# A change to a kernel

A Trainium2 kernel in Tile for eight cores. Each change is traced through the code before it is run; then its result is given, and at the end why.

## The inputs

From the reference program:

~~~python
D_MODEL = 1024
BATCH = 1
SEQ = 512
DEPTH = 2
N_MIXERS = 2
N_HEADS = 16
A_LATENT = 128
A_VHEAD = 64
IDX_HEADS = 8
IDX_DIM = 64
TOPK_MAX = 256
Q_BLOCK = 128
B_KV_HEADS = 2
B_HEAD_DIM = 64
WINDOW = 128
D_FF = ((8 * D_MODEL + 3 * 256 - 1) // (3 * 256)) * 256
REL_BUCKETS = 32
REL_MAX_DIST = 128
EPS = 1e-6
A_SIZES = [N_HEADS * A_LATENT, A_LATENT, IDX_HEADS * IDX_DIM, IDX_DIM, IDX_HEADS]
A_IN = sum(A_SIZES)
B_SIZES = [N_HEADS * B_HEAD_DIM, B_KV_HEADS * B_HEAD_DIM, B_KV_HEADS * B_HEAD_DIM]
B_IN = sum(B_SIZES)
N_A_LAYERS = (DEPTH + 1) // 2
N_B_LAYERS = DEPTH // 2
kernel_name = "hybrid_dsa_swa_sink_t5bias_swiglu"
_drawn_inputs = setup_float32
def setup_float32(seed: int = 0) -> dict:
    key = jax.random.key(0)
    ks = jax.random.split(key, 20)
    f = jnp.float32
    def w(k, shape, fan_in):
        return jax.random.normal(k, shape, f) * (fan_in ** -0.5)
    def gain(k, shape):
        return 1.0 + 0.02 * jax.random.normal(k, shape, f)
    return {
        "x": jax.random.normal(ks[0], (BATCH, SEQ, D_MODEL), f),
        "rel_bias": 0.5 * jax.random.normal(ks[1], (REL_BUCKETS, N_HEADS), f),
        "attn_norm": gain(ks[2], (DEPTH, D_MODEL)),
        "ffn_norm": gain(ks[3], (DEPTH, D_MODEL)),
        "final_norm": gain(ks[4], (D_MODEL,)),
        "a_w_in": w(ks[5], (N_A_LAYERS, D_MODEL, A_IN), D_MODEL),
        "a_latent_norm": gain(ks[6], (N_A_LAYERS, A_LATENT)),
        "a_w_uv": w(ks[7], (N_A_LAYERS, N_HEADS, A_LATENT, A_VHEAD), A_LATENT),
        "a_w_out": w(ks[8], (N_A_LAYERS, N_HEADS * A_VHEAD, D_MODEL), N_HEADS * A_VHEAD),
        "b_w_in": w(ks[9], (N_B_LAYERS, D_MODEL, B_IN), D_MODEL),
        "b_b_in": 0.02 * jax.random.normal(ks[10], (N_B_LAYERS, B_IN), f),
        "b_sinks": 0.5 * jax.random.normal(ks[11], (N_B_LAYERS, N_HEADS), f),
        "b_w_out": w(ks[12], (N_B_LAYERS, N_HEADS * B_HEAD_DIM, D_MODEL), N_HEADS * B_HEAD_DIM),
        "b_b_out": 0.02 * jax.random.normal(ks[13], (N_B_LAYERS, D_MODEL), f),
        "ffn_w_gate_up": w(ks[14], (DEPTH, D_MODEL, 2 * D_FF), D_MODEL),
        "ffn_w_down": w(ks[15], (DEPTH, D_FF, D_MODEL), D_FF),
    }
def setup_float32(seed=0):
    import zlib
    import numpy as np
    out = dict(_drawn_inputs(seed))
    spreads = {}
    factors = {'ffn_norm': 2.842,
     'final_norm': 8.289,
     'a_latent_norm': 6.796,
     'b_b_in': 21.914,
     'b_sinks': 31.51,
     'b_b_out': 18.451}
    for name, (base, spread) in spreads.items():
        noise = np.random.default_rng([zlib.crc32(name.encode()), seed]).standard_normal(out[name].shape)
        drawn = base * np.exp(spread * noise) if base else spread * noise
        out[name] = __import__('jax').numpy.asarray(drawn.astype(out[name].dtype))
    for name, factor in factors.items():
        out[name] = (out[name] * factor).astype(out[name].dtype)
    return out
def setup_inputs():
    return {k: jnp.asarray(v).astype(jnp.bfloat16) for k, v in setup_float32(0).items()}
~~~

## The kernel

This version passes the check below.

~~~python
import ml_dtypes
import numpy as np
import concourse.bass as bass
from concourse import mybir
G8 = [list(range(8))]
BF = mybir.dt.bfloat16
F32 = mybir.dt.float32
AF = mybir.ActivationFunctionType
ALU = mybir.AluOpType
AX = mybir.AxisListType
NEG = -1e30
DFF_C = 352
EPS = 1e-6
ALL = ("core_a", "core_b", "hbm")
def input_shard_spec():
    return {
        "rel_bias": (None, ALL),
        "a_w_uv": (None, ALL, None, None),
        "a_w_out": (None, ALL, None),
        "b_sinks": (None, ALL),
        "b_w_out": (None, ALL, None),
        "ffn_w_down": (None, ALL, None),
    }
def _bucket(n):
    n = np.maximum(n, 0)
    nf = np.maximum(n, 16).astype(np.float32)
    large = 16 + (np.log(nf / np.float32(16)) / np.float32(np.log(8.0)) * np.float32(16)).astype(np.int32)
    large = np.minimum(large, 31)
    return np.where(n < 16, n, large)
def _consts():
    c = {}
    p = np.arange(128)
    eye = np.eye(128, dtype=np.float32)
    c["eyes"] = np.concatenate([eye, eye[127 - (8 * (p % 16) + p // 16)].T], axis=1).astype(ml_dtypes.bfloat16)
    z = np.zeros((128, 16 + 128), np.float32)
    z[p, p % 16] = 1.0
    z[2 * ((p % 64) // 16) + p // 64, 16 + p] = 1.0
    c["sel"] = z
    for name, m, w0, blocks in (("cm1", 48, 128, {1: 0}), ("cm2", 64, 256, {2: 0, 3: 1})):
        cm = np.full((8, m, w0), NEG, np.float32)
        for core in range(8):
            for blk, x in blocks.items():
                w = 64 * (blk + 1)
                for hf in range(2):
                    for t in range(16):
                        tok = 128 * blk + 8 * t + core
                        s = hf * w + np.arange(w)
                        s = s // 128 * 128 + 8 * (s % 16) + s % 128 // 16
                        cm[core, 16 * (hf * 2 + x) + t, :w] = np.where(s <= tok, -1e-25 * s, NEG)
        c[name] = cm
    oh = np.zeros((33, 768), np.float32)
    x = np.arange(384)
    rel = 255 - x
    b = _bucket(rel)
    oh[b, x] = 1.0
    oh[31, :384] -= 1.0
    oh[32, :384] = (rel < 0)
    oh[b, 384 + x] += 1.0
    oh[32, 384:] = (rel < 0) | (rel >= 128)
    c["oh"] = oh.astype(ml_dtypes.bfloat16)
    return c
class Plan:
    LAT = 0.16
    def __init__(self, slots):
        self.eng = {}
        self.done = {}
        self.slots = {k: [0.0] * n for k, n in slots.items()}
        self.run_list = []
        self.fill = None
        self.slack = 0.02
    def add(self, gen, at=0.0, prio=None, first=None):
        self.run_list.append([gen, first, at, prio or (lambda: (0, 0))])
    def _start(self, rq):
        t = rq["at"]
        for d in rq["deps"]:
            if isinstance(d, str):
                if d not in self.done:
                    return None
                d = self.done[d]
            t = max(t, d)
        ready = t
        for tag in set(rq["alloc"]):
            n = rq["alloc"].count(tag)
            s = sorted(v for v in self.slots[tag] if v is not None)
            if len(s) < n:
                return None
            t = max(t, s[n - 1])
        for e in rq["eng"]:
            t = max(t, self.eng.get(e, 0.0))
        rq["pick"] = None
        if rq["alt"]:
            rq["pick"] = min((max(t, self.eng.get(e, 0.0)) + d + rq["bias"].get(e, 0.0), e) for e, d in rq["alt"].items())[1]
            t = max(t, self.eng.get(rq["pick"], 0.0))
        return t, ready
    def _step(self, item, token):
        try:
            item[1] = item[0].send(token)
            item[1]["at"] = item[2]
        except StopIteration:
            self.run_list.remove(item)
    def go(self):
        for it in list(self.run_list):
            if it[1] is None:
                self._step(it, None)
            else:
                it[1]["at"] = it[2]
        while self.run_list:
            cands = []
            for it in self.run_list:
                s = self._start(it[1])
                if s is not None:
                    cands.append((s[0], s[1], it))
            lim = min(c[0] for c in cands) + self.slack
            t, _, it = min((c for c in cands if c[0] <= lim), key=lambda c: (c[2][3](), c[0], c[1]))
            rq = it[1]
            end = t
            if rq["pick"]:
                rq["eng"] = {rq["pick"]: rq["alt"][rq["pick"]]}
            if "PE" in rq["eng"] and self.fill:
                self.fill(t - self.eng.get("PE", 0.0))
            for e, d in rq["eng"].items():
                self.eng[e] = t + d
                end = max(end, t + d)
            if rq["dma"]:
                end = max(t + 0.55, self.eng.get("dma", 0.0)) + rq["dma"]
                self.eng["dma"] = end
                end += 0.3
            for tag in rq["alloc"]:
                s = self.slots[tag]
                k = min((v, k) for k, v in enumerate(s) if v is not None)[1]
                s[k] = None
                rq["held"].append((tag, k))
            for h in rq["free"]:
                for tag, k in h:
                    self.slots[tag][k] = end + self.LAT
            token = end + self.LAT
            if rq["sets"]:
                self.done[rq["sets"]] = token
            self._step(it, token)
def rq(eng, deps=(), alloc=(), held=None, free=(), sets=None, dma=0.0, alt=None, bias=None):
    return dict(eng=eng, deps=deps, alloc=list(alloc), held=[] if held is None else held, free=free, sets=sets, dma=dma, alt=alt, bias=bias or {})
def mm(n, cols=128):
    return n * max(0.035, 0.062 * cols / 128)
def act(cols):
    return (cols + 130) / 1200.0
def dve(cols):
    return (cols + 65) / 960.0
def kernel(tc, ins, outs):
    nc = tc.nc
    ins = {k: v[:] for k, v in ins.items()}
    pid = nc.partition_id()
    C = _consts()
    d_eyes = nc.inline_tensor(C["eyes"], name="c_eyes")
    d_sel = nc.inline_tensor(C["sel"], name="c_sel")
    d_cm1 = nc.inline_tensor(C["cm1"], name="c_cm1")
    d_cm2 = nc.inline_tensor(C["cm2"], name="c_cm2")
    d_oh = nc.inline_tensor(C["oh"], name="c_oh")
    line = nc.dram_tensor("bias_line", [2, 768], BF)
    with tc.sbuf_pool(name="w", bufs=1) as wp, tc.sbuf_pool(name="s", bufs=1) as sp, \
            tc.psum_pool(name="pbig", bufs=1) as pbig, tc.psum_pool(name="pfl", bufs=1) as pfl, tc.manual_schedule():
        def big(slot, shape, dt=F32):
            if isinstance(slot, tuple):
                slot = slot[1]
            return pbig.tile(shape, dt, name=f"big{slot}", tag=f"b{slot}")
        zf = sp.tile([128, 512], BF, name="zf")
        nc.vector.memset(zf[:], 0.0)
        flt = pfl.tile([128, 512], F32, name="flt")
        def keep_warm(n):
            for _ in range(n):
                nc.tensor.matmul(flt[:], lhsT=zf[:, 0:128], rhs=zf[:], start=True, stop=True)
        fpool = tc.sbuf_pool(name="f", bufs=1)
        fp = fpool.__enter__()
        nc.scalar.preload_act_table_set("natural_log_exp_and_others")
        kvh = pid // 4
        xrow = fp.tile([64, 1024], BF, name="xrow")
        xv = ins["x"][0].rearrange("(j r) d -> r j d", r=8)
        eyes = sp.tile([128, 256], BF, name="eyes")
        vec = fp.tile([16, 128], BF, name="vec")
        win = ins["a_w_in"][0].rearrange("(k p) f -> p k f", p=128)
        w_ki = fp.tile([128, 8, 72], BF, name="w_ki")
        w_qi = [fp.tile([128, 2, 640], BF, name=f"w_qi{c}") for c in range(4)]
        rbx = fp.tile([33, 2], BF, name="rbx")
        oh = fp.tile([33, 768], BF, name="oh")
        self_ = sp.tile([128, 144], F32, name="self")
        latg = fp.tile([64, 128], BF, name="latg")
        cm1 = sp.tile([48, 128], F32, name="cm1")
        cm2 = sp.tile([64, 256], F32, name="cm2")
        w_q = wp.tile([128, 8, 256], BF, name="w_q")
        def load_qi(e, c):
            e.dma_start(out=w_qi[c][:], in_=win[:, 2 * c:2 * c + 2, 2048:2688])
        nc.gpsimd.dma_start(out=vec[:], in_=ins["attn_norm"].rearrange("l (k p) -> (l k) p", p=128))
        nc.gpsimd.dma_start(out=rbx[0:32, :], in_=ins["rel_bias"])
        nc.gpsimd.dma_start(out=oh[:], in_=d_oh[:])
        nc.scalar.dma_start(out=eyes[:], in_=d_eyes[:])
        nc.scalar.dma_start(out=w_ki[:], in_=win[:, :, 2688:2760])
        nc.sync.dma_start(out=xrow[:], in_=xv[bass.ds(pid, 1)].rearrange("o j d -> (o j) d"))
        load_qi(nc.sync, 0)
        load_qi(nc.sync, 1)
        load_qi(nc.sync, 2)
        load_qi(nc.sync, 3)
        nc.gpsimd.dma_start(out=self_[:], in_=d_sel[:])
        nc.gpsimd.dma_start(out=latg[:], in_=ins["a_latent_norm"].to_broadcast([64, 128]))
        ident = eyes[:, 0:128]
        anti = eyes[:, 128:256]
        nc.vector.memset(rbx[32:33, :], NEG)
        ones = sp.tile([128, 128], BF, name="ones")
        nc.vector.memset(ones[:], 1.0)
        epsc = sp.tile([128, 1], F32, name="epsc")
        nc.vector.memset(epsc[:], EPS)
        vec2 = sp.tile([35, 128], BF, name="vec2")
        w_uv = wp.tile([128, 2, 64], BF, name="w_uv")
        w_ao = wp.tile([128, 1024], BF, name="w_ao")
        w_bq = wp.tile([128, 8, 128], BF, name="w_bq")
        w_bkv = wp.tile([128, 8, 128], BF, name="w_bkv")
        sinkb = sp.tile([128, 2], BF, name="sinkb")
        w_bo = wp.tile([128, 1024], BF, name="w_bo")
        w_gu = [wp.tile([128, 8, 2, 384], BF, name=f"w_gu{l}") for l in range(2)]
        w_dn = [wp.tile([128, 3, 1024], BF, name=f"w_dn{l}") for l in range(2)]
        bwin = ins["b_w_in"][0].rearrange("(k p) f -> p k f", p=128)
        kx = sp.tile([128, 8, 64], F32, name="kx")
        kvx = sp.tile([128, 4, 128], BF, name="kvx")
        kvtx = sp.tile([128, 8, 64], BF, name="kvtx")
        hx = sp.tile([128, 8, 8, 64], BF, name="hx")
        mx1 = sp.tile([128, 3, 128], BF, name="mx1")
        mx2 = sp.tile([128, 4, 256], BF, name="mx2")
        rsx = [[sp.tile([128, 8, 8, 16], BF, name=f"rsx{s}_{b}") for b in range(4)] for s in range(4)]
        agx = [[sp.tile([128, 8, 8, 16], BF, name=f"agx{s}_{b}") for b in range(4)] for s in range(3)]
        ox = sp.tile([128, 4, 1024], BF, name="ox")
        outsx = [kx[:], kvx[:], kvtx[:], hx[:], mx1[:], mx2[:], ox[:]] + [t[:] for r in rsx for t in r] + [t[:] for r in agx for t in r]
        NS = 6 + 16 + 12 + 4
        with tc.collective(replica_groups=G8, shared_outs=outsx, sems=NS) as cc:
            slot = [0]
            def send(dst, src, acq=None, **kw):
                s = cc.sems[slot[0]]
                slot[0] += 1
                inc = cc.remote_dma_broadcast_einops(dst, src, remote_sem=s, **kw)
                cc.wait_inc(s, inc, acquire=[dst if acq is None else acq])
            qbd = fp.tile([128, 3, 2, 4, 16], F32, name="qbd")
            nc.vector.memset(qbd[:], 0.0)
            selw = fp.tile([128, 3, 208], F32, name="selw")
            nc.vector.memset(selw[:], 0.0)
            nc.gpsimd.memset(vec2[:], 0.0)
            for l in range(2):
                nc.gpsimd.memset(w_gu[l][:, :, :, 352:384], 0.0)
            keep_warm(7)
            gps = big(2, [128, 16], BF)
            nc.tensor.transpose(gps[:], vec[:], ident[0:16, 0:16])
            gA = sp.tile([128, 16], F32, name="gA")
            nc.vector.tensor_copy(gA[:], gps[:])
            xps = [big(i, [128, 4, 64], BF) for i in range(2)]
            for k in range(8):
                nc.tensor.transpose(xps[k // 4][:, k % 4, :], xrow[:, 128 * k:128 * k + 128], ident[0:64, 0:64])
            keep_warm(1)
            xg0 = fp.tile([128, 8, 64], F32, name="xg0")
            sq0 = fp.tile([128, 8, 64], BF, name="sq0")
            hh = fp.tile([128, 8, 64], BF, name="hh")
            hl = fp.tile([128, 8, 64], BF, name="hl")
            x0 = fp.tile([128, 8, 64], F32, name="x0")
            hv = [slice(0, 4), slice(4, 8)]
            for i in range(2):
                nc.scalar.activation(sq0[:, hv[i]], xps[i][:], AF.Square)
                nc.vector.tensor_tensor(out=xg0[:, hv[i]], in0=xps[i][:], in1=gA[:, hv[i]].unsqueeze(2).to_broadcast([128, 4, 64]), op=ALU.mult)
            rs0 = fp.tile([128, 64], F32, name="rs0")
            for i in range(2):
                nc.scalar.copy(hh[:, hv[i]], xg0[:, hv[i]])
                nc.vector.tensor_tensor(out=hl[:, hv[i]], in0=xg0[:, hv[i]], in1=hh[:, hv[i]], op=ALU.subtract)
            sm0 = big(2, [128, 512])
            ss0 = sm0[:, 0:64]
            for k in range(8):
                nc.tensor.matmul(ss0, lhsT=ones[:], rhs=sq0[:, k, :], start=(k == 0), stop=(k == 7))
            def rstd(out, ss, d):
                nc.scalar.activation(out, ss, AF.Ln, scale=1.0 / d, bias=epsc[0:ss.shape[0], 0:1])
                nc.scalar.activation(out, out, AF.Exp, scale=-0.5)
            rstd(rs0[:], ss0, 1024)
            kps = big(3, [72, 64])
            keep_warm(1)
            for i, h in enumerate((hh, hl)):
                for k in range(8):
                    nc.tensor.matmul(kps[:], lhsT=w_ki[:, k, :], rhs=h[:, k, :], start=(k == 0 and i == 0), stop=(k == 7 and i == 1))
            ki = fp.tile([128, 64], F32, name="ki")
            wT = fp.tile([8, 48], F32, name="wT")
            nc.vector.tensor_tensor(out=ki[0:64, :], in0=kps[0:64, :], in1=rs0[0:64, :], op=ALU.mult)
            gki = nc.vector.tensor_tensor(out=ki[64:128, :], in0=kps[0:64, :], in1=rs0[0:64, :], op=ALU.mult)
            send(kx[:], ki[:], repeat="R p f -> S p R f")
            h0 = fp.tile([128, 8, 64], BF, name="h0")
            gh0 = nc.vector.tensor_tensor(out=h0[:], in0=xg0[:], in1=rs0[:].unsqueeze(1).to_broadcast([128, 8, 64]), op=ALU.mult)
            send(hx[:], h0[:], repeat="R p k t -> S p R k t")
            nc.scalar.copy(wT[:], kps[64:72, 16:64])
            for i in range(2):
                nc.scalar.copy(x0[:, hv[i]], xps[i][:])
            nc.sync.dma_start(out=cm1[:], in_=d_cm1[bass.ds(pid, 1)].rearrange("o p f -> (o p) f"))
            def after(dma, g):
                tc.add_manual_dep(dma.ins, g.ins.name, mybir.DependencyInfo(mybir.DependencyClass.Sync, mybir.DependencyReason.DATA), reason="order the loads")
            after(nc.sync.dma_start(out=w_q[:], in_=win[:, :, bass.ds(pid * 256, 256)]), gh0)
            nc.sync.dma_start(out=cm2[:], in_=d_cm2[bass.ds(pid, 1)].rearrange("o p f -> (o p) f"))
            qps = [big(4, [128, 48])[:], big(2, [128, 48])[:], big(5, [128, 48])[:], big(6, [128, 48])[:]]
            for c in (0, 1, 2, 3):
                for i, h in enumerate((hh, hl)):
                    for k in range(2):
                        st, en = (c == 0 and k == 0 and i == 0), (c == 3 and k == 1 and i == 1)
                        for f in range(4):
                            nc.tensor.matmul(qps[f], lhsT=w_qi[c][:, k, 128 + 128 * f:256 + 128 * f], rhs=h[:, 2 * c + k, 16:64], start=st, stop=en)
                if c == 2:
                    wps2 = big(3, [128, 3, 16])
                    nc.tensor.matmul(wps2[:].rearrange("p g t -> p (g t)"), lhsT=self_[0:8, 16:144], rhs=wT[:], start=True, stop=True)
                    wtmp = fp.tile([128, 3, 16], F32, name="wtmp")
                    nc.vector.tensor_tensor(out=wtmp[:], in0=wps2[:], in1=self_[:, 0:16].unsqueeze(1).to_broadcast([128, 3, 16]), op=ALU.mult)
                    nc.gpsimd.tensor_copy(selw[:, :, 96:112], wtmp[:])
                if c < 2:
                    keep_warm(1)
            for f in range(4):
                for par in range(2):
                    pp = slice(64 * par, 64 * par + 64)
                    e = nc.vector.tensor_copy if f < 2 else nc.scalar.copy
                    e(qbd[pp, :, par, f, :], qps[f][pp, :].rearrange("p (g t) -> p g t", g=3))
            cps = big(4, [64, 128])
            for k in range(8):
                nc.tensor.matmul(cps[:], lhsT=h0[:, k, :], rhs=w_qi[k // 2][:, k % 2, 0:128], start=(k == 0), stop=(k == 7))
            lsb = fp.tile([2, 768], BF, name="lsb")
            lps = [big(v, [2, 384]) for v in range(2)]
            for v in range(2):
                nc.tensor.matmul(lps[v][:], lhsT=rbx[:], rhs=oh[:, 384 * v:384 * v + 384], start=True, stop=True)
            nc.scalar.copy(lsb[:, 0:384], lps[0][:])
            nc.scalar.copy(lsb[:, 384:768], lps[1][:])
            nc.sync.dma_start(out=line[:], in_=lsb[:])
            hk = sp.tile([128, 2, 2, 256], BF, name="hk")
            hank = [hk[:, 0], hk[:, 1]]
            for v in range(2):
                base = line[0:1, 384 * v:384 * v + 256]
                nc.sync.dma_start(out=hk[:, v], in_=bass.AP(base.tensor, base.offset, [[1, 128], [768, 2], [1, 256]]))
            sc1 = sp.tile([48, 128], F32, name="sc1")
            sc2 = sp.tile([64, 256], F32, name="sc2")
            rw = [fp.tile([128, 128 * (g + 2)], F32, name=f"rw{g}") for g in range(3)]
            fin = [None, None]
            def dots(bk, g, c0, n, eng):
                dps = big(bk, [128, 512])
                nb = n // 128
                nc.tensor.matmul(dps[:, 0:n].rearrange("p (b r t) -> p b r t", r=8, t=16), lhsT=qbd[:, g].rearrange("p a j t -> p (a j t)"),
                                 rhs=kx[:].rearrange("p r (b t) -> p b r t", b=4)[:, c0 // 128:c0 // 128 + nb], start=True, stop=True)
                if eng:
                    nc.scalar.activation(rw[g][:, c0:c0 + n], dps[:, 0:n], AF.Relu)
                else:
                    nc.vector.tensor_scalar(out=rw[g][:, c0:c0 + n], in0=dps[:, 0:n], scalar1=0.0, scalar2=None, op0=ALU.max)
            def headsum(sps, m, gs, xs):
                last = (gs[-1], 1)
                for g in gs:
                    n = 64 * (g + 2)
                    for hf_ in range(2):
                        x = xs[g] + hf_ * 2
                        nc.tensor.matmul(sps[:, 0:n], lhsT=selw[:, g, 96 - 16 * x:96 - 16 * x + m], rhs=rw[g][:, hf_ * n:hf_ * n + n], start=(g == gs[0] and hf_ == 0), stop=((g, hf_) == last))
            def topk(key, sc, m, w, rows, dst, nx):
                half = m - rows
                cost = (w + 66) / 960.0
                wk = [sp.tile([m, w], F32, name=f"wk{key}{i}") for i in range(2)]
                srt = sp.tile([m, 128], F32, name=f"srt{key}")
                cur = sc
                t = 0.0
                for it in range(16):
                    t = yield rq({"DVE": cost}, [t])
                    nc.vector.max(out=srt[:, 8 * it:8 * it + 8], in_=cur[:])
                    if it < 15:
                        t = yield rq({"DVE": cost}, [t])
                        nxt = wk[it % 2]
                        nc.vector.match_replace(out=nxt[:], in_to_replace=srt[:, 8 * it:8 * it + 8], in_values=cur[:], imm_value=-3e38)
                        cur = nxt
                t = yield rq({"DVE": 0.14}, [t])
                srt2 = sp.tile([rows, 128], F32, name=f"srt2{key}")
                nc.vector.tensor_copy(srt2[:], srt[half:m, :])
                t = yield rq({"DVE": 0.2}, [t])
                mrg = sp.tile([rows, 128], F32, name=f"mrg{key}")
                nc.vector.tensor_tensor(out=mrg[:], in0=srt[0:rows, :], in1=srt2[:, ::-1], op=ALU.max)
                t = yield rq({"DVE": 0.2}, [t])
                nc.vector.tensor_reduce(out=thr[key][0:rows, :], in_=mrg[:], axis=AX.X, op=ALU.min)
                t = yield rq({"DVE": 0.07}, [t])
                nc.vector.tensor_copy(thr[key][half:m, :], thr[key][0:rows, :])
                t = yield rq({"DVE": (w / 2 + 66) / 960.0}, [t])
                msk = sp.tile([m, w], BF, name=f"msk{key}")
                nc.vector.tensor_scalar(out=msk[:], in0=sc[:], scalar1=thr[key][:, 0:1], scalar2=NEG, op0=ALU.is_lt, op1=ALU.mult)
                t = yield rq({"Pool": 0.1}, [t], dma=0.2 * nx, sets=f"mask{key}")
                send(dst[:], msk[:], repeat="R (x t) f -> S (R t) x f", sizes={"x": nx, "t": 16})
            thr = {1: sp.tile([48, 1], F32, name="thr1"), 2: sp.tile([64, 1], F32, name="thr2")}
            nc.gpsimd.memset(thr[1][:], 0.0)
            tk1 = topk(1, sc1, 48, 128, 16, mx1, 3)
            tk2 = topk(2, sc2, 64, 256, 32, mx2, 4)
            tk1_rq = tk1.send(None)
            dots(5, 0, 0, 128, 1)
            dots(6, 0, 128, 128, 0)
            dots(1, 2, 0, 256, 1)
            csq = fp.tile([64, 128], F32, name="csq")
            css = fp.tile([64, 1], F32, name="css")
            nc.scalar.activation(csq[:], cps[:], AF.Square, accum_out=css[:])
            crs = fp.tile([64, 1], F32, name="crs")
            rstd(crs[:], css[:], 128)
            sps1 = big(0, [48, 128])
            headsum(sps1, 48, (0,), {0: 0})
            nc.vector.tensor_tensor(out=sc1[:], in0=sps1[:], in1=cm1[:], op=ALU.add)
            tk1_rq = tk1.send(0.0)
            kv = fp.tile([64, 128], BF, name="kv")
            nc.vector.scalar_tensor_tensor(out=kv[:], in0=cps[:], scalar=crs[:, 0:1], in1=latg[:], op0=ALU.mult, op1=ALU.mult)
            dots(5, 2, 256, 256, 1)
            kvps = big(3, [128, 64], BF)
            nc.tensor.transpose(kvps[:], kv[:], ident[0:64, 0:64])
            kvt = fp.tile([128, 64], BF, name="kvt")
            gkv = nc.scalar.copy(kvt[:], kvps[:])
            send(kvtx[:], kvt[:], repeat="R p f -> S p R f")
            send(kvx[:], kv[:], repeat="R (b t) f -> S (R t) b f", sizes={"b": 4, "t": 16})
            dots(6, 1, 0, 384, 1)
            for _ in range(8):
                tk1_rq = tk1.send(0.0)
            sps2 = big(2, [64, 256])
            headsum(sps2, 64, (2, 1), {1: 0, 2: 1})
            xT = []
            for b in range(4):
                t = sp.tile([128, 8, 16], F32, name=f"xT{b}")
                nc.gpsimd.tensor_copy(t[:], x0[:, :, 16 * b:16 * b + 16])
                xT.append(t)
            kvT = sp.tile([128, 512], BF, name="kvT")
            nc.gpsimd.tensor_copy(kvT[:].rearrange("p (b r t) -> p b r t", r=8, t=16), kvtx[:].rearrange("p r (b t) -> p b r t", b=4))
            fpool.__exit__(None, None, None)
            rpool = tc.sbuf_pool(name="r", bufs=4, reuse_waits="tile")
            rp = rpool.__enter__()
            rpool3 = tc.sbuf_pool(name="r3", bufs=3, reuse_waits="tile")
            rp3 = rpool3.__enter__()
            qB, kB, vB = {}, {}, {}
            for b in range(4):
                qB[b] = sp.tile([128, 2, 128], BF, name=f"qB{b}")
                nc.gpsimd.memset(qB[b][:], 0.0)
            nc.vector.tensor_tensor(out=sc2[:], in0=sps2[:], in1=cm2[:], op=ALU.add)
            P = Plan({"big": 7})
            credit = [0.0]
            def fill(gap):
                credit[0] += max(gap, 0.0) * 0.58 / 0.263
                n = int(min(credit[0], gap / 0.28))
                credit[0] -= n
                keep_warm(n)
            P.fill = fill
            inflight = [gkv]
            def gated(out, in_, after=None):
                dma = nc.sync.dma_start(out=out, in_=in_)
                g = inflight[-2] if len(inflight) > 1 else inflight[0]
                if after is None:
                    g = gkv
                else:
                    inflight.append(dma)
                tc.add_manual_dep(dma.ins, g.ins.name, mybir.DependencyInfo(mybir.DependencyClass.Sync, mybir.DependencyReason.DATA), reason="pace the weight loads")
            def loads():
                def ffn_parts(l):
                    gv = ins["ffn_w_gate_up"][l].rearrange("(k p) f -> p k f", p=128)
                    for j in range(2):
                        for k in range(0, 8, 4):
                            yield w_gu[l][:, k:k + 4, j, 0:352], gv[:, k:k + 4, bass.ds(pid * 352 + j * 2816, 352)]
                    yield w_dn[l][:, 0:1], ins["ffn_w_down"][l, 0:128].rearrange("(j p) d -> p j d", p=128)
                    yield w_dn[l][:, 1:2], ins["ffn_w_down"][l, 128:256].rearrange("(j p) d -> p j d", p=128)
                    yield w_dn[l][0:96, 2], ins["ffn_w_down"][l, 256:352]
                yield rq({"SP": 0.1})
                smalls = [(vec2[0:16, :], ins["ffn_norm"].rearrange("l (k p) -> (l k) p", p=128)),
                          (vec2[16:24, :], ins["final_norm"].rearrange("(k p) -> k p", p=128)),
                          (vec2[24:32, :], ins["b_b_out"][0].rearrange("(k p) -> k p", p=128)),
                          (vec2[32:33, :], ins["b_b_in"][:, bass.ds(pid * 128, 128)]),
                          (vec2[33:34, 0:64], ins["b_b_in"][:, bass.ds(kvh * 64 + 1024, 64)]),
                          (vec2[34:35, 64:128], ins["b_b_in"][:, bass.ds(kvh * 64 + 1152, 64)]),
                          (sinkb[:], ins["b_sinks"].to_broadcast([128, 2])),
                          (w_uv[:], ins["a_w_uv"][0].rearrange("h r d -> r h d")), (w_ao[:], ins["a_w_out"][0])]
                parts = list(ffn_parts(0))
                for o, i in parts[0:2]:
                    gated(o, i, 1)
                for o, i in smalls:
                    gated(o, i)
                parts = parts[2:]
                parts += [(w_bq[:], bwin[:, :, bass.ds(pid * 128, 128)]), (w_bkv[:, :, 0:64], bwin[:, :, bass.ds(kvh * 64 + 1024, 64)]),
                          (w_bkv[:, :, 64:128], bwin[:, :, bass.ds(kvh * 64 + 1152, 64)]), (w_bo[:], ins["b_w_out"][0])]
                parts += list(ffn_parts(1))
                t = 4.0
                for n, (o, i) in enumerate(parts):
                    t = yield rq({"SP": 1.5}, [t])
                    gated(o, i, 1)
            gB = sp.tile([128, 35], F32, name="gB")
            bqs = sp.tile([128, 1], F32, name="bqs")
            def small_gains():
                h = []
                t = yield rq({"PE": 0.1}, [3.0], alloc=["big"], held=h)
                ps = big(h[0], [128, 36], BF)
                nc.tensor.transpose(ps[:, 0:35], vec2[:], ident[0:35, 0:35])
                t = yield rq({"DVE": 0.25}, [t], free=[h], sets="gB")
                nc.vector.tensor_copy(gB[:], ps[:, 0:35])
                nc.vector.tensor_scalar(out=bqs[:], in0=gB[:, 32:33], scalar1=0.125, scalar2=None, op0=ALU.mult)
            def gain(i):
                return gA[:, 8 * i:8 * i + 8] if i < 2 else gB[:, 8 * i - 16:8 * i - 8]
            def either(n, deps, **kw):
                return rq({}, deps, alt={"ACT": act(n), "DVE": dve(n)}, **kw)
            def copy(r, out, in_):
                (nc.scalar.copy if r["pick"] == "ACT" else nc.vector.tensor_copy)(out, in_)
            def scatter(stage, b, yps, t, dn):
                a = rp.tile([128, 8, 8, 16], BF, name="a2a", tag="a2a")
                tt = [0, 0]
                for hf in range(2):
                    r = either(512, [t[hf]], free=[dn[hf:hf + 1]])
                    tt[hf] = yield r
                    copy(r, a[:, 4 * hf:4 * hf + 4], yps[hf][:])
                t = yield rq({"Pool": 0.1}, tt, dma=0.73)
                send(rsx[stage][b][:], a[:], rearrange="R p S d t -> S p R d t")
                return t
            def residual(stage, b, t, gidx, bias):
                if bias:
                    yield rq({"Pool": 0.3}, ["gB"])
                    nc.gpsimd.tensor_tensor(out=xT[b][:], in0=xT[b][:], in1=gain(5).unsqueeze(2).to_broadcast([128, 8, 16]), op=ALU.add)
                h = []
                r = rq({}, [t], alloc=["big"], held=h, alt={"PE": mm(8), "DVE": 1.25}, bias={"DVE": 0.5})
                t = yield r
                ps = big(h[0], [128, 256])
                part = rsx[stage][b]
                if r["pick"] == "PE":
                    acc = ps[:, 0:128].rearrange("p (k t) -> p k t", k=8)
                    for c in range(8):
                        nc.tensor.matmul(acc, lhsT=ident, rhs=part[:, c], start=(c == 0), stop=(c == 7))
                else:
                    acc_t = rp.tile([128, 8, 16], F32, name="acc", tag="acc")
                    acc = acc_t[:]
                    nc.vector.tensor_reduce(out=acc, in_=part[:].rearrange("p r k t -> p k t r"), axis=AX.X, op=ALU.add)
                t = yield rq({"DVE": 0.2}, [t])
                x = sp.tile([128, 8, 16], F32, name=f"x{stage}_{b}")
                nc.vector.tensor_tensor(out=x[:], in0=acc, in1=xT[b][:], op=ALU.add)
                xT[b] = x
                t1 = yield rq({"ACT": 0.2}, [t])
                sq = rp.tile([128, 8, 16], BF, name="sq", tag="sq")
                nc.scalar.activation(sq[:], x[:], AF.Square)
                t2 = yield rq({"Pool": 0.35}, [t, "gB"])
                xg = rp.tile([128, 8, 16], F32, name="xg", tag="xg")
                nc.gpsimd.tensor_tensor(out=xg[:], in0=x[:], in1=gain(gidx).unsqueeze(2).to_broadcast([128, 8, 16]), op=ALU.mult)
                t = yield rq({"PE": mm(1)}, [t1])
                nc.tensor.matmul(ps[:, 128:256], lhsT=ones[:], rhs=sq[:].rearrange("p k t -> p (k t)"), start=True, stop=True)
                t = yield rq({"DVE": 0.2}, [t], free=[h])
                ss = rp.tile([128, 16], F32, name="ss", tag="ss")
                nc.vector.tensor_reduce(out=ss[:], in_=ps[:, 128:256].rearrange("p (k t) -> p t k", k=8), axis=AX.X, op=ALU.add)
                t = yield rq({"ACT": 0.4}, [t])
                rs = rp.tile([128, 16], F32, name="rs", tag="rs")
                rstd(rs[:], ss[:], 1024)
                r = rq({}, [t, t2], alt={"DVE": 0.2, "Pool": 0.36})
                t = yield r
                hb = rp.tile([128, 8, 16], BF, name="hb", tag="hb")
                (nc.vector if r["pick"] == "DVE" else nc.gpsimd).tensor_tensor(out=hb[:], in0=xg[:], in1=rs[:].unsqueeze(1).to_broadcast([128, 8, 16]), op=ALU.mult)
                return hb, t
            def gather(stage, b, hb, t):
                t = yield rq({"Pool": 0.1}, [t], dma=0.73)
                send(agx[stage][b][:], hb[:], repeat="R p k t -> S p R k t")
                return t
            def softmax(lg, cols, t, cs):
                nm = rp.tile([128, 2], F32, name="nm", tag="nm")
                sm = rp.tile([128, 2], F32, name="sm_", tag="sm_")
                rc = rp.tile([128, 2], F32, name="rc", tag="rc")
                pr = [rp3.tile([128, 520], BF, name=f"pr{h}", tag=f"pr{h}") for h in range(2)]
                dg = [rp3.tile([128, 128], BF, name=f"dg{h}", tag=f"dg{h}") for h in range(2)]
                pt = [rp3.tile([128, 4, 128], BF, name=f"pt{h}", tag=f"pt{h}") for h in range(2)]
                n = cols.stop - cols.start
                tm, te, td, tt, tv = [0, 0], [0, 0], [0, 0], [0, 0], [0, 0]
                for h in range(2):
                    tm[h] = yield rq({"DVE": dve(n)}, [t[h]])
                    nc.vector.tensor_reduce(out=nm[:, h:h + 1], in_=lg[h][:, cols], axis=AX.X, op=ALU.max, negate=True)
                for h in range(2):
                    te[h] = yield rq({"ACT": act(n) + 0.1}, [tm[h]])
                    nc.scalar.activation(pr[h][:, cols], lg[h][:, cols], AF.Exp, bias=nm[:, h:h + 1], accum_out=sm[:, h:h + 1])
                for h in range(2):
                    td[h] = yield rq({"DVE": 0.08}, [te[h]])
                    nc.vector.reciprocal(rc[:, h:h + 1], sm[:, h:h + 1])
                    r = rq({}, [td[h]], alt={"DVE": 0.17, "ACT": 0.2})
                    td[h] = yield r
                    if r["pick"] == "ACT":
                        nc.scalar.activation(dg[h][:], ident, AF.Copy, scale=rc[:, h:h + 1])
                    else:
                        nc.vector.tensor_scalar(out=dg[h][:], in0=ident, scalar1=rc[:, h:h + 1], scalar2=None, op0=ALU.mult)
                    tt[h] = yield rq({"PE": mm(len(cs))}, [td[h]])
                    for i, c in enumerate(cs):
                        nc.tensor.matmul(lg[h][:, 128 * i:128 * i + 128], lhsT=pr[h][:, c:c + 128], rhs=dg[h][:], start=True, stop=True)
                m = len(cs)
                for h in range(2):
                    src = lg[h][:, 0:128 * m].rearrange("p (c t) -> p c t", c=m)
                    r = either(128 * m, [tt[h]])
                    tv[h] = yield r
                    copy(r, pt[h][:, 0:m], src)
                return pt, tv
            def spread(ap):
                return ap.rearrange("p (x t r) -> p x r t", r=8, t=16)
            def attn_a(b):
                nk = b + 1
                n = 128 * nk
                hq = []
                t = yield rq({"PE": mm(16)}, [2.2 * b], alloc=["big"], held=hq)
                qp = big(hq[0], [128, 2, 128])
                for h in range(2):
                    for k in range(8):
                        nc.tensor.matmul(qp[:, h, :].rearrange("p (r t) -> p r t", r=8), lhsT=w_q[:, k, 128 * h:128 * h + 128],
                                         rhs=hx[:, :, k, 16 * b:16 * b + 16], start=(k == 0), stop=(k == 7))
                t = yield rq({"ACT": act(256)}, [t], free=[hq])
                qT = sp.tile([128, 2, 128], BF, name=f"qT{b}")
                nc.scalar.mul(qT[:], qp[:], 128.0 ** -0.5)
                hl_ = []
                tl = [0, 0]
                lg = []
                lo = max(0, n - 256)
                tl[0] = yield rq({"PE": mm(2, n) + mm(1, 256)}, [t, "hank"] + ([f"mask{min(b, 2)}"] if b else []), alloc=["big", "big"], held=hl_)
                for h in range(2):
                    if h:
                        tl[1] = yield rq({"PE": mm(2, n) + mm(1, 256)}, [])
                    lg.append(big(hl_[h], [128, 512]))
                    nc.tensor.matmul(lg[h][:, 0:n], lhsT=qT[:, h, :], rhs=kvT[:, 0:n], start=True, stop=False)
                    nc.tensor.matmul(lg[h][:, lo:n].rearrange("p (x r t) -> p x r t", r=8, t=16), lhsT=anti, rhs=spread(hank[0][:, h, 256 - (n - lo):256]), start=False, stop=b == 0)
                    if b > 0:
                        m = mx1[:, 0:3:2, :] if b == 1 else mx2[:, b - 2:b + 1:2, 0:64 * nk]
                        nc.tensor.matmul(lg[h][:, 0:n].rearrange("p (x s) -> p x s", x=2), lhsT=ident, rhs=m, start=False, stop=True)
                pt, tv = yield from softmax(lg, slice(0, n), tl, [128 * j for j in range(nk)])
                oT = [rp3.tile([128, 128], BF, name=f"oT{h}", tag=f"oT{h}") for h in range(2)]
                to = [0, 0]
                for h in range(2):
                    t = yield rq({"PE": mm(nk)}, [tv[h]])
                    for j in range(nk):
                        nc.tensor.matmul(lg[h][:, 0:128], lhsT=kvx[:, j, :], rhs=pt[h][:, j], start=(j == 0), stop=(j == nk - 1))
                    r = either(128, [t])
                    to[h] = yield r
                    copy(r, oT[h][:], lg[h][:, 0:128])
                t = yield rq({"PE": mm(2)}, to)
                for h in range(2):
                    nc.tensor.matmul(lg[0][64 * h:64 * h + 64, 256:384], lhsT=w_uv[:, h, :], rhs=oT[h][:], start=True, stop=True)
                r = either(128, [t], free=[hl_])
                t = yield r
                ov = rp3.tile([128, 128], BF, name="ov", tag="ov")
                copy(r, ov[:], lg[0][:, 256:384])
                dn = []
                t = yield rq({"PE": mm(16, 64)}, [t], alloc=["big", "big"], held=dn)
                yps = [big(dn[hf], [128, 4, 8, 16]) for hf in range(2)]
                for hf in range(2):
                    for d in range(8):
                        nc.tensor.matmul(yps[hf][:, :, d, :], lhsT=w_ao[:, 128 * d:128 * d + 128], rhs=ov[:, 64 * hf:64 * hf + 64].rearrange("p (s t) -> p s t", s=4), start=True, stop=True)
                return (yield from scatter(0, b, yps, [t, t], dn))
            def ffn(l, b, t):
                ag = agx[2 * l][b]
                hg = []
                ps = []
                tj = [0, 0]
                for f in range(3):
                    tj[0] = yield rq({"PE": mm(8)}, [t], alloc=["big", "big"] if f == 0 else [], held=hg)
                    if f == 0:
                        ps = [big(hg[i], [128, 3, 128]) for i in range(2)]
                    for k in range(8):
                        nc.tensor.matmul(ps[0][:, f, :].rearrange("p (r t) -> p r t", r=8), lhsT=w_gu[l][:, k, 0, 128 * f:128 * f + 128],
                                         rhs=ag[:, :, k, :], start=(k == 0), stop=(k == 7))
                th = rp3.tile([128, 3, 128], F32, name="th", tag="th")
                t1 = yield rq({"ACT": act(384)}, [tj[0]])
                nc.scalar.activation(th[:], ps[0][:], AF.Exp, scale=-1.0)
                for f in range(3):
                    tj[1] = yield rq({"PE": mm(8)}, [])
                    for k in range(8):
                        nc.tensor.matmul(ps[1][:, f, :].rearrange("p (r t) -> p r t", r=8), lhsT=w_gu[l][:, k, 1, 128 * f:128 * f + 128],
                                         rhs=ag[:, :, k, :], start=(k == 0), stop=(k == 7))
                    if f == 0:
                        t1 = yield rq({"DVE": 0.28}, [t1])
                        nc.vector.tensor_scalar(out=th[:], in0=th[:], scalar1=1e18, scalar2=None, op0=ALU.min)
                    elif f == 1:
                        t1 = yield rq({"ACT": 2 * act(384)}, [t1])
                        nc.scalar.activation(th[:], th[:], AF.Ln, bias=1.0)
                        nc.scalar.activation(th[:], th[:], AF.Exp, scale=-1.0)
                    else:
                        t1 = yield rq({"DVE": dve(384)}, [t1])
                        nc.vector.tensor_tensor(out=th[:], in0=ps[0][:], in1=th[:], op=ALU.mult)
                t = yield rq({"DVE": dve(384)}, [t1, tj[1]], free=[hg])
                ac = rp3.tile([128, 3, 128], BF, name="ac", tag="ac")
                nc.vector.tensor_tensor(out=ac[:], in0=th[:], in1=ps[1][:], op=ALU.mult)
                dn = []
                ty = [0, 0]
                for hf in range(2):
                    ty[hf] = yield rq({"PE": mm(24, 68)}, [t], alloc=[] if hf else ["big", "big"], held=dn)
                    if hf == 0:
                        yps = [big(dn[i], [128, 4, 8, 16]) for i in range(2)]
                    for d in range(8):
                        for f in range(3):
                            q = 128 if f < 2 else 96
                            nc.tensor.matmul(yps[hf][:, :, d, :], lhsT=w_dn[l][0:q, f, 128 * d:128 * d + 128], rhs=ac[0:q, f, 64 * hf:64 * hf + 64].rearrange("p (s t) -> p s t", s=4), start=(f == 0), stop=(f == 2))
                return (yield from scatter(1 + 2 * l, b, yps, ty, dn))
            def attn_b(b, t):
                ag = agx[1][b]
                hq = []
                tq = yield rq({"PE": mm(8)}, [t, "gB"], alloc=["big", "big"], held=hq)
                qp = big(hq[0], [128, 128])
                kp = big(hq[1], [128, 3, 128])
                def proj(w, out):
                    for k in range(8):
                        nc.tensor.matmul(out.rearrange("p (r t) -> p r t", r=8), lhsT=w[:, k, :], rhs=ag[:, :, k, :], start=(k == 0), stop=(k == 7))
                proj(w_bq, qp[:])
                tk_ = yield rq({"PE": mm(8)}, [])
                proj(w_bkv, kp[:, 0, :])
                t1 = yield rq({"ACT": 0.4}, [tq])
                for h in range(2):
                    hp = slice(64 * h, 64 * h + 64)
                    nc.scalar.activation(qB[b][hp, h, :], qp[hp, :], AF.Identity, bias=bqs[hp, 0:1], scale=0.125)
                kB[b] = sp.tile([128, 128], BF, name=f"kB{b}")
                t3 = yield rq({"DVE": 0.2}, [tk_])
                vt = rp.tile([128, 128], BF, name="vt", tag="vt")
                nc.vector.tensor_scalar(out=vt[64:128, :], in0=kp[64:128, 0, :], scalar1=gB[64:128, 34:35], scalar2=None, op0=ALU.add)
                t2 = yield rq({"DVE": 0.4}, [tk_])
                for h in range(2):
                    nc.vector.tensor_scalar(out=kB[b][64 * h:64 * h + 64, :], in0=kp[0:64, 0, :], scalar1=gB[0:64, 33:34], scalar2=None, op0=ALU.add)
                t3 = yield rq({"PE": 0.06}, [t2])
                nc.tensor.matmul(kp[:, 2, 0:64], lhsT=vt[64:128, :], rhs=ident[64:128, 64:128], start=True, stop=True)
                t3 = yield rq({"DVE": 0.15}, [t3], free=[hq], sets=f"kv{b}")
                vB[b] = sp.tile([128, 64], BF, name=f"vB{b}")
                nc.vector.tensor_copy(vB[b][:], kp[:, 2, 0:64])
                kbs = [b] if b == 0 else [b - 1, b]
                o0 = 256 - 128 * len(kbs)
                hl_ = []
                lg = []
                tl = [0, 0]
                for h in range(2):
                    tl[h] = yield rq({"PE": mm(2 * len(kbs)) + 0.03}, [t1, t2] + ([f"kv{b - 1}"] if b else []), alloc=[] if h else ["big", "big"], held=hl_)
                    lg.append(big(hl_[h], [128, 512]))
                    for kb in kbs:
                        c0 = 128 * (kb - b + 1)
                        nc.tensor.matmul(lg[h][:, c0:c0 + 128], lhsT=qB[b][:, h, :], rhs=kB[kb][:], start=True, stop=False)
                        nc.tensor.matmul(lg[h][:, c0:c0 + 128].rearrange("p (x r t) -> p x r t", r=8, t=16), lhsT=anti, rhs=spread(hank[1][:, h, c0:c0 + 128]), start=False, stop=True)
                    nc.tensor.matmul(lg[h][:, 256:257], lhsT=ident, rhs=sinkb[:, h:h + 1], start=True, stop=True)
                pt, tv = yield from softmax(lg, slice(o0, 257), tl, [128 * (kb - b + 1) for kb in kbs])
                t = yield rq({"PE": mm(2 * len(kbs))}, tv + [t3])
                for h in range(2):
                    for i, kb in enumerate(kbs):
                        nc.tensor.matmul(lg[0][64 * h:64 * h + 64, 384:512], lhsT=vB[kb][:], rhs=pt[h][:, i], start=(i == 0), stop=(i == len(kbs) - 1))
                r = either(128, [t], free=[hl_])
                t = yield r
                ov = rp3.tile([128, 128], BF, name="ov", tag="ov")
                copy(r, ov[:], lg[0][:, 384:512])
                dn = []
                t = yield rq({"PE": mm(16, 64)}, [t], alloc=["big", "big"], held=dn)
                yps = [big(dn[hf], [128, 4, 8, 16]) for hf in range(2)]
                for hf in range(2):
                    for d in range(8):
                        nc.tensor.matmul(yps[hf][:, :, d, :], lhsT=w_bo[:, 128 * d:128 * d + 128], rhs=ov[:, 64 * hf:64 * hf + 64].rearrange("p (s t) -> p s t", s=4), start=True, stop=True)
                return (yield from scatter(2, b, yps, [t, t], dn))
            def final(b, h, t):
                hf = []
                t = yield rq({"PE": mm(8)}, [t], alloc=["big", "big"], held=hf)
                fps = [big(hf[i], [16, 4, 128], BF) for i in range(2)]
                for k in range(8):
                    nc.tensor.transpose(fps[k // 4][:, k % 4, :], h[:, k, :], ident)
                orow = rp.tile([128, 8, 8, 16], BF, name="orow", tag="a2a")[0:16].rearrange("p s d t -> p (s d t)")
                t1 = yield rq({"ACT": act(512)}, [t])
                nc.scalar.copy(orow[:, 0:512], fps[0][:].rearrange("p k d -> p (k d)"))
                t2 = yield rq({"DVE": dve(512)}, [t], free=[hf])
                nc.vector.tensor_copy(orow[:, 512:1024], fps[1][:].rearrange("p k d -> p (k d)"))
                t = yield rq({"Pool": 0.1}, [t1, t2], dma=0.73)
                send(ox[:, b, :], orow, repeat="R t f -> S (t R) f")
                yield rq({"SP": 0.1}, [t])
                nc.sync.dma_start(out=outs[0][0, 128 * b:128 * b + 128, :], in_=ox[:, b, :])
            stage = [0] * 4
            def chain(b):
                t = yield from attn_a(b)
                stage[b] = 1
                hb, t = yield from residual(0, b, t, 2, False)
                t = yield from gather(0, b, hb, t)
                stage[b] = 2
                t = yield from ffn(0, b, t)
                stage[b] = 3
                hb, t = yield from residual(1, b, t, 1, False)
                t = yield from gather(1, b, hb, t)
                stage[b] = 4
                t = yield from attn_b(b, t)
                stage[b] = 5
                hb, t = yield from residual(2, b, t, 3, True)
                t = yield from gather(2, b, hb, t)
                stage[b] = 6
                t = yield from ffn(1, b, t)
                stage[b] = 7
                hb, t = yield from residual(3, b, t, 4, False)
                yield from final(b, hb, t)
            def rank(b):
                return lambda: (stage[b], b)
            P.done["hx"] = 0.0
            P.done["hank"] = 0.0
            P.add(loads())
            P.add(tk1, prio=lambda: (-2, 0), first=tk1_rq)
            P.add(tk2, 4, prio=lambda: (-29, 0))
            P.add(small_gains())
            for b in range(4):
                P.add(chain(b), prio=rank(b))
            P.go()
            rpool3.__exit__(None, None, None)
            rpool.__exit__(None, None, None)
~~~

## The check

Each version is built for the chip and then run in the instruction-level simulator with its race detector on. The run must end, and the outputs must be finite and agree with the reference within bounds. A version can fail by a data race, a semaphore race, a deadlock, NaN or inf, wrong values, a read of memory that it has not written, or a refusal by the build. The simulator fills memory that was never written with NaN and refuses most reads of bytes that still belong to an earlier tile. Tile gives a tile its slot at its first write; tiles of one tag take their slots in the order in which the code first writes them, while other ready work may be reordered; a deadlock over slots is found when the kernel is built.

## Change 1, to the kernel above

~~~diff
--- before.py
+++ after.py
@@ -316,18 +316,6 @@
             cps = big(4, [64, 128])
             for k in range(8):
                 nc.tensor.matmul(cps[:], lhsT=h0[:, k, :], rhs=w_qi[k // 2][:, k % 2, 0:128], start=(k == 0), stop=(k == 7))
-            lsb = fp.tile([2, 768], BF, name="lsb")
-            lps = [big(v, [2, 384]) for v in range(2)]
-            for v in range(2):
-                nc.tensor.matmul(lps[v][:], lhsT=rbx[:], rhs=oh[:, 384 * v:384 * v + 384], start=True, stop=True)
-            nc.scalar.copy(lsb[:, 0:384], lps[0][:])
-            nc.scalar.copy(lsb[:, 384:768], lps[1][:])
-            nc.sync.dma_start(out=line[:], in_=lsb[:])
-            hk = sp.tile([128, 2, 2, 256], BF, name="hk")
-            hank = [hk[:, 0], hk[:, 1]]
-            for v in range(2):
-                base = line[0:1, 384 * v:384 * v + 256]
-                nc.sync.dma_start(out=hk[:, v], in_=bass.AP(base.tensor, base.offset, [[1, 128], [768, 2], [1, 256]]))
             sc1 = sp.tile([48, 128], F32, name="sc1")
             sc2 = sp.tile([64, 256], F32, name="sc2")
             rw = [fp.tile([128, 128 * (g + 2)], F32, name=f"rw{g}") for g in range(3)]
@@ -386,6 +374,18 @@
             dots(5, 0, 0, 128, 1)
             dots(6, 0, 128, 128, 0)
             dots(1, 2, 0, 256, 1)
+            lsb = fp.tile([2, 768], BF, name="lsb")
+            lps = [big(2 + v, [2, 384]) for v in range(2)]
+            for v in range(2):
+                nc.tensor.matmul(lps[v][:], lhsT=rbx[:], rhs=oh[:, 384 * v:384 * v + 384], start=True, stop=True)
+            nc.scalar.copy(lsb[:, 0:384], lps[0][:])
+            nc.scalar.copy(lsb[:, 384:768], lps[1][:])
+            nc.sync.dma_start(out=line[:], in_=lsb[:])
+            hk = sp.tile([128, 2, 2, 256], BF, name="hk")
+            hank = [hk[:, 0], hk[:, 1]]
+            for v in range(2):
+                base = line[0:1, 384 * v:384 * v + 256]
+                nc.sync.dma_start(out=hk[:, v], in_=bass.AP(base.tensor, base.offset, [[1, 128], [768, 2], [1, 256]]))
             csq = fp.tile([64, 128], F32, name="csq")
             css = fp.tile([64, 1], F32, name="css")
             nc.scalar.activation(csq[:], cps[:], AF.Square, accum_out=css[:])
@@ -405,7 +405,7 @@
             send(kvtx[:], kvt[:], repeat="R p f -> S p R f")
             send(kvx[:], kv[:], repeat="R (b t) f -> S (R t) b f", sizes={"b": 4, "t": 16})
             dots(6, 1, 0, 384, 1)
-            for _ in range(8):
+            for _ in range(12):
                 tk1_rq = tk1.send(0.0)
             sps2 = big(2, [64, 256])
             headsum(sps2, 64, (2, 1), {1: 0, 2: 1})
~~~

### Trace

1. The hunks, in order.
 - Hunk 1 removes the bias-line block after `cps`: `lsb`, `lps` on tags b0 and b1, two matmuls, two ScalarE copies, the store to `line`, and the two loads into `hk`.
 - Hunk 2 puts the same block after `dots(1, 2, 0, 256, 1)`, with `lps` on tags b2 and b3 (`big(2 + v, ...)`).
 - Hunk 3 changes `range(8)` to `range(12)` for the `tk1.send(0.0)` calls before `sps2`.

2. Slots of b2 and b3 (bufs=1). The b2 writes in code order are `gps`, `sm0`, `qps[1]`, then the new `lps[0]`, then `sps2 = big(2, [64, 256])`. The last reader of `qps[1]` is the `qbd` copy for f=1, which stands before `cps`. The b3 writes are `kps`, `wps2`, the new `lps[1]`, then `kvps`. `kps` is last read by `wT`; `wps2` is last read by `wtmp`. Every reader of the old tile precedes the new first write in code, so no wait points backwards. `lps[0]` is read by `nc.scalar.copy(lsb[:, 0:384], ...)`, before `sps2` and `kvps` are written. Closed.

3. Slots of b0 and b1. Before, b1 went `xps[1]`, `lps[1]`, `dots(1, 2, 0, 256, 1)`. Now `dots` on bank 1 follows `xps[1]` directly. Readers of `xps[1]`: Square, the `xg0` product, and `nc.scalar.copy(x0[:, hv[i]], xps[i][:])`, all earlier in code. b0: `xps[0]`, then `sps1 = big(0, [48, 128])`; its readers are earlier too. b4 holds `cps` until the `kv` product, and nothing else takes b4 in between. Closed.

4. Shapes and operands. `lps` is [2, 384] F32, 1536 bytes, inside a 2 KiB bank. lhsT `rbx` [33, 2] and rhs `oh` [33, 768] contract over 33 partitions; both are BF. They were loaded by GpSimd DMA, with row 32 of `rbx` from the memset. These tiles belong to `fp`, which closes at `fpool.__exit__`, after the new place. `lsb` is also in `fp` and its store is issued before the exit. Nothing changes in total space, since the same tiles exist. `start=True, stop=True` on separate banks disturbs no open group: the `dots` groups are single matmuls, and the `qps` group on b2 has ended.

5. Names. Are `hk` or `hank` read between the old and new places? `hank` is read in `attn_a` and `attn_b` only, which run under `P.go()`. `sc1`, `sc2`, `rw` and the definitions do not use them. The `line` loads read DRAM that the store writes; `line` is a tensor from `nc.dram_tensor`, and store, loads and their order relative to one another are the same as before. The two loads still follow the store in code on `nc.sync`. The Trainium skill's DMA page says a queue does not order such a pair and that a completion wait is needed; that wait comes from the dependency tracking of the framework, on the same accesses as before. The moved lines alter nothing in the pair.

6. Order on queues under `manual_schedule`. ScalarE order: relu of `dots(5,...)`, relu of `dots(1,2)`, then the `lsb` copies, then `csq`. PE order: three `dots`, two bias matmuls, then `headsum`. `dots` needs `kx`, which arrives by the first broadcast; it waits on remote cores. The bias block now waits behind that. Does any send of `kx` depend on the bias block? `send(kx[:], ki[:])` precedes it and uses `ki` only. The next sends, `kvtx` and `kvx`, come after on every core alike. No cycle.

7. The loop of `tk1`. `tk1.send(None)` reaches the first yield. `tk1.send(0.0)` after `sc1` emits max 0 and stops at the match_replace yield of it=0. Yields are max, replace alternately: 16 + 15 = 31 in the loop. Each send emits one instruction. After 1 + 8 = 9 emissions formerly: max 0, rep 0, ..., max 4. Now 1 + 12 = 13: max 0, rep 0, ..., rep 5, max 6, stopping at the yield for replace 6. That is below 31, so no StopIteration and no `send` of `mx1` occurs here; the slot numbering of `cc.sems` stays in order kx, hx, kvtx, kvx.

8. Does the earlier emission touch the memory of `fp`? `wk`, `srt` come from `sp`, allocated inside `topk` at the first resumption. `sp` persists. `tk1_rq` is handed to `P.add(tk1, first=tk1_rq)`, a yielded request with `[t]` = 0.0, and `go` sets its "at". The four extra DVE operations precede the `sc2` add; DVE does `sps2` add later, while PE `headsum` does not wait on DVE except through `rw[0]`, already written.

9. Planner effects. The plan starts with `tk1` four yields further; model times differ, so the generated order of chains may differ, including engine picks. Sends in the plan take semaphores by count, identical on each core since the planner is deterministic and independent of `pid`. The count of sends is unchanged at 38, equal to `NS = 6 + 16 + 12 + 4`. Slot availability in the plan is bookkept through `held` and `free`, so code order stays valid for b0..b6. The pools `rp` with 4 bufs and `rp3` with 3 are not modelled by the plan. `rp3` could in principle deadlock if four chains hold `pr` at once, out of order. Each `softmax` holds two big slots, and 7 allow at most three such holders; `lg` is freed only after `ov`'s copy, which is the last reader of `oT`, `pr` and `pt`. For `ffn`, `th` and `ac` are held with two slots until `hg` frees; `ac` then outlives it into `dn`. Rank favours one chain order, and a moderate shift does not break this by the printed lines. Could `rp` tiles (4 chains, each one of a tag) exceed 4? A chain holds one at a time per tag, so no.

10. Forecast: a pass. The riskiest new access is the `lps` write into bank 2 against the `qps[1]` reads, closed by the `qbd` copies standing earlier in code and tracked. The residual risk is the altered plan order.

Verdict before the run: it passes the check (chance of passing: 90 in 100).

### Result

The version passed the check.

## Why change 1 passed

A near version deadlocked:

~~~text
concourse.bass_interp.DeadlockException: Deadlock detected!
Tile big4_405 (needed by I-407, InstMatmult from kernel.py::380) is waiting for a slot of tag 'b4' of pool 'pbig' (bufs=1); all of that tag's slots are held by big4_374.
If the tiles on a line above must be live at the same time, raise bufs= for their tag or give some of them another tag.
Core 0, ins I-409, InstTensorCopy from kernel.py::382 deadlocked waiting for instruction I-407, InstMatmult from kernel.py::380 to complete in instruction I-409
Core 0, ins I-410, InstDMACopy from kernel.py::383 deadlocked waiting for instruction I-409, InstTensorCopy from kernel.py::382 to complete in instruction I-410
[cut]
~~~

From that version to this one:

~~~diff
--- before.py
+++ after.py
@@ -376,5 +376,5 @@
             dots(1, 2, 0, 256, 1)
             lsb = fp.tile([2, 768], BF, name="lsb")
-            lps = [big(2 + 2 * v, [2, 384]) for v in range(2)]
+            lps = [big(2 + v, [2, 384]) for v in range(2)]
             for v in range(2):
                 nc.tensor.matmul(lps[v][:], lhsT=rbx[:], rhs=oh[:, 384 * v:384 * v + 384], start=True, stop=True)
~~~

The new place puts the bias block while `cps = big(4, [64, 128])` is still live: its readers, `nc.scalar.activation(csq[:], cps[:], ...)` and the `kv` product, come later in the code. The banks chosen for `lps` therefore decide the case, since every tag of `pbig` has one slot.

The line that holds is `lps = [big(2 + v, [2, 384]) for v in range(2)]`. Banks 2 and 3 last held `qps[1]` and `wps2`, whose last readers (the `qbd` copies and `wtmp`) stand earlier. `sps2` and `kvps` take those tags only after the `lsb` copies.

The near version had `big(2 + 2 * v, ...)`, so `lps[1]` took bank 4. Its message says `big4_405`, needed by matmul I-407, waits for tag 'b4', held by `big4_374`. I-409, a copy, then waits for I-407, and I-410, a DMA, for I-409. By the code, `big4_374` is `cps`; `csq` stands behind the `lsb` copy on ScalarE, and `kv` needs `crs`, made from `css`, which that same `csq` activation writes through `accum_out`. So the slot's release waits on its own next user.

The deciding rule, one slot per tag released only after its tile's last use, on engines whose order `manual_schedule` fixes, comes from the message (`bufs=1`) and the code. The earlier kernel wrote the bias rows to banks 0 and 1, so `cps` was untouched there.

On a chip. No chip run of this version is shown, and a pass in the simulator leaves that open.

The trace in hindsight. The forecast was right. Step 3 decided it ("nothing else takes b4 in between"), with step 2 for banks 2 and 3.

Step 8 is false in "except through `rw[0]`": `headsum(sps2, 64, (2, 1), ...)` reads `rw[2]` and `rw[1]`, both written by ScalarE. Step 9 is false in "`ov`'s copy, which is the last reader of `oT`, `pr` and `pt`": that copy reads `lg[0]`; matmuls read the other three last.

The 13 emissions and 38 sends recount correctly. Step 9's "a moderate shift does not break this" was a guess about the plan's order; the pass settles it for this version only.

To carry over. When a block that takes single-slot PSUM tags is moved later, list for each tag the tile then live and check that all its readers stand before the block's first write; here bank 4 still had `csq` and `kv` to come.
